# A change to a kernel

A Trainium2 kernel in raw Bass. Each change is traced through the code before it is run; then its result is given, and at the end why.

## The inputs

From the reference program:

~~~python
D_MODEL = 1024
BATCH = 1
SEQ = 256
DEPTH = 2
N_HEADS = 16
HEAD_DIM = D_MODEL // N_HEADS
N_MIXERS = 2
GRID_W = 64
NA_ROWS = 8
NA_COLS = 16
DIL_GROUPS = ((128, 1), (512, 4), (2048, 16))
N_GROUPS = len(DIL_GROUPS)
BAND_BLOCK = 128
D_FF = -(-8 * D_MODEL // (3 * 256)) * 256
RMS_EPS = 1e-6
NEG_INF = -1e30
N_A_LAYERS = (DEPTH + 1) // 2
N_B_LAYERS = DEPTH // 2
DEPTH_2 = 1
CTX_LEN = 256
N_MOD = 6
ADA_SCALE = 0.5
LN_EPS = 1e-5
DN_ALPHA = (2 * DEPTH_2) ** 0.25
DN_BETA = (8 * DEPTH_2) ** -0.25
SSD_HEADS = 8
SSD_HEAD_DIM = 64
SSD_INNER = SSD_HEADS * SSD_HEAD_DIM
SSD_GROUPS = 2
SSD_STATE = 128
SSD_CONV = 3
SSD_CHUNK = 128
SSD_XBC = SSD_INNER + 2 * SSD_GROUPS * SSD_STATE
RWKV_HEADS = 4
RWKV_HEAD_DIM = 64
RWKV_WIDTH = RWKV_HEADS * RWKV_HEAD_DIM
RWKV_DECAY_LORA = 64
RWKV_ICLR_LORA = 64
RWKV_GATE_LORA = 128
RWKV_COLS = 3 * RWKV_WIDTH + 2 * RWKV_DECAY_LORA + 2 * RWKV_ICLR_LORA + RWKV_GATE_LORA
RWKV_LNX_EPS = 64e-5
GLA_HEADS = 4
GLA_KEY_DIM = 32
def setup_inputs(seed=0):
    out = dict(first_inputs(seed))
    for name, value in second_inputs(seed + 1).items():
        if name != "x":
            out[name + "_2"] = value
    return out
def setup_inputs(seed=0):
    import zlib
    import numpy as np
    out = dict(_drawn_inputs(seed))
    spreads = {}
    factors = {'ctx_2': 16.051,
     'c_ctx_2': 5.481,
     'ada_b_2': 2.754,
     'ssd_conv_b_2': 56.67,
     'ssd_dt_bias_2': 37.24,
     'ssd_a_log_2': 30.752,
     'ssd_d_2': 170.854,
     'ssd_norm_w_2': 45.488,
     'rwkv_mu_2': 3.347,
     'rwkv_w0_2': 11.426,
     'rwkv_w2_2': 58.982,
     'rwkv_a0_2': 8.0,
     'rwkv_a2_2': 7.732,
     'rwkv_kk_2': 200.0,
     'rwkv_ka_2': 6.956,
     'rwkv_rk_2': 5.953,
     'rwkv_lnx_w_2': 200.0,
     'rwkv_lnx_b_2': 200.0,
     'gla_gu_2': 17.46,
     'gla_gb_2': 24.003,
     'gla_norm_w_2': 200.0,
     'ln2_b_2': 2.804}
    for name, (base, spread) in spreads.items():
        noise = np.random.default_rng([zlib.crc32(name.encode()), seed]).standard_normal(out[name].shape)
        drawn = base * np.exp(spread * noise) if base else spread * noise
        out[name] = jnp.asarray(drawn.astype(out[name].dtype))
    for name, factor in factors.items():
        out[name] = (out[name] * factor).astype(out[name].dtype)
    return out
~~~

## The kernel

This version passes the check below. Parts that the changes do not touch are left out, as marked.

~~~python
from contextlib import ExitStack
import numpy as np
import concourse.bass as bass
from concourse import mybir
F32 = mybir.dt.float32
F32R = mybir.dt.float32r
I32 = mybir.dt.int32
BF16 = mybir.dt.bfloat16
ALU = mybir.AluOpType
ACT = mybir.ActivationFunctionType
X = mybir.AxisListType.X
P = 128
D = 1024
KC = D // P
SEQ = 256
CTX = 256
NT = SEQ // P
ALL = CTX + SEQ
DEPTH = 2
HEADS = 16
HD = 64
# ... lines 22 to 25 left out
GROUPS = 3
# ... lines 27 to 35 left out
EXPERTS = 64
# ... lines 37 to 100 left out
SECOND_USE = {
    "sd_skip": ("sd_a", 1), "sd_xdt_n": ("sd_u", 1),
    "rk_faded": ("sd_ln", 1),
    "shifted": ("ex_silu", 2 * N_FF), "gl_out": ("ex_chain", 4 * N_FF), "mod2_rows": ("qkv_moved0", 24), "x_rows0": ("mod_rows2", 128), "x_rows1": ("mod_rows3", 128), "x_wrapped": ("na_bias_ready", 4), "rows_first": ("eps_set", 3), "mod_done": ("x_hi", 2), "xr_hi": ("na_scores", 48), "xr_lo": ("na_exp", 32), "picked": ("na_turned", 16), "gates": ("na_pT", 16),
# ... lines 105 to 116 left out
def constants():
# ... lines 118 to 120 left out
    f["ident"] = (p == i)
# ... lines 122 to 128 left out
    for d in range(2):
# ... lines 130 to 138 left out
        for n in range(7):
# ... lines 140 to 146 left out
            f[f"lev{d}_{n}"] = a
# ... lines 148 to 157 left out
    for d in range(2):
        for n in range(7):
            s = 1 << n
            same_blk = p // (2 * s) == i // (2 * s)
            first, second = p % (2 * s) < s, i % (2 * s) >= s
            masks.append(same_blk & (first & second if d == 0 else ~first & ~second))
# ... lines 164 to 179 left out
    for t in range(NT):
# ... lines 181 to 186 left out
        first = np.arange(P)[:, None] < 64
        nd[:, t, SEQ:SEQ + 64] = np.where(first, by4, by16)
        nd[:, t, SEQ + 64:SEQ + 128] = np.where(first, by16, by4)
# ... lines 190 to 193 left out
    return names, {"cst": np.concatenate(parts, 1), "lev_masks": masks, "tri_masks": fm, "rk_masks": blocks,
                   "neg_dist": nd.reshape(P, -1), "na_window": win}
def program(nc, d, out, names):
    ctx = ExitStack()
    sems = {}
    def S(name):
        name = SECOND_USE.get(name, (name, 0))[0]
        if name not in sems:
            sems[name] = ctx.enter_context(nc.semaphore(name))
        return sems[name]
# ... lines 204 to 229 left out
    def bank(b, n=512, off=0):
        return psum[:, b, off:off + n]
# ... lines 232 to 235 left out
    cst = alloc(sum(n for _, n in names.values()))
    x_tok = alloc(NT, D)
    def C(name):
        o, n = names[name]
        return cst[:, o:o + n]
    ident = C("ident")
# ... lines 242 to 264 left out
    x_hi_f, x_hi = both("x_hi", split_at, KC, SEQ)
# ... lines 266 to 269 left out
    hid_hi_f, hid_hi = both("hid_hi", hid_at, 2, 2 * SEQ)
# ... lines 271 to 273 left out
    def split_product(pe, out, lhs, rhs, start, stop, **kw):
        for k, (a, b) in enumerate(((0, 0), (0, 1), (1, 0))):
            ins = pe.matmul(out, lhs[a], rhs[b], start=start and k == 0, stop=stop and k == 2, **kw)
# ... lines 277 to 376 left out
        eng.wait_ge(S("norm_turned"), 4 * 5 + c // 2 + 1)
        scale, shift, o = modT[:, 1, 0, c:c + 1], modT[:, 0, 0, c:c + 1], uT[:, c, CTX:ALL]
        if c % 2 == 0:
            ins = nc.scalar.activation(o, turned_bank(0, c), ACT.Identity, scale=scale, bias=shift)
        else:
            ins = nc.vector.tensor_scalar(o, turned_bank(0, c), scale, shift, ALU.mult, ALU.add)
        ins.then_inc(S("norm_T"), 1)
    def root_table(act):
        act.activation(stat[:, 1, 8:9], rms_eps, ACT.Sqrt)
    def rms_root_act(act):
        k = norm_n["act"]
        for t in range(NT):
            if k:
                act.wait_ge(S("x_added"), NT * (k - 1) + t + 1)
            else:
                act.wait_ge(S("x_in"), 16)
            link(act, "act", act.activation(xn[:, t, :], x_tok[:, t, :], ACT.Square, accum_out=stat[:, 0, 2 + t:3 + t]))
            act.activation(stat[:, 1, 2 + t:3 + t], stat[:, 0, 2 + t:3 + t], ACT.Sqrt, bias=rms_eps, scale=1.0 / D
                           ).then_inc(S("norm_root"), 1)
    def turned_bank(first, c):
        return bank((first + c) % 8, SEQ)
    def by_residue(a):
        return a.rearrange("p (i r) -> p r i", r=4)
    def residues(a):
        return a.rearrange("p (r i) -> p r i", r=4)
    def rms_hi_act(act, gain, first, turned=False):
        k = norm_n["act"]
        norm_n["act"] += 1
        for q in range(4):
            act.wait_ge(S("norm_turned"), 4 * k + q + 1)
            for c in (2 * q, 2 * q + 1):
                o, i = x_hi[:, c, :], turned_bank(first, c)
                if turned:
                    o, i = residues(o), by_residue(i)
                act.activation(o, i, ACT.Copy, scale=gain[:, c:c + 1]).then_inc(S("norm_T"), 1)
    def rms_rows_dve(dve):
        k = norm_n["dve"]
        for t in range(NT):
            dve.wait_ge(S("norm_root"), NT * k + t + 1)
            link(dve, "dve", dve.reciprocal(stat[:, 3, 2 + t:3 + t], stat[:, 1, 2 + t:3 + t]))
            dve.tensor_scalar(xn[:, t, :], x_tok[:, t, :], stat[:, 3, 2 + t:3 + t], None, ALU.mult
                              ).then_inc(S("norm_rows"), 1)
    def rms_lo_dve(dve, gain, first, turned=False):
        k = norm_n["dve"]
        norm_n["dve"] += 1
        for c in range(KC):
            dve.wait_ge(S("norm_T"), KC * k + c + 1)
            o, i, hi = x_lo[:, c, :], turned_bank(first, c), x_hi_f[:, c, :]
# ... lines 425 to 436 stand in the diff
                for c in (2 * q, 2 * q + 1):
# ... lines 438 to 443 stand in the diff
                for t in range(NT):
                    ins = pe.transpose(bank(q, P, (c % 2) * SEQ + t * P),
                                       rows[:, t, :].rearrange("p (i c) -> p c i", c=KC)[:, c, :], ident)
            ins.then_inc(S(done), 1)
    def rows_product(pe, key, parts):
        for i in range(D // 256):
            w = take_split(pe, KC, 256)
            for t in range(NT):
                o = banks(4 + 2 * t, 2)[:, 256 * i:256 * i + 256]
                tok = slice(t * P, (t + 1) * P)
                for c in range(KC):
                    if i == 0 and t == 0 and c in parts:
                        x_part(pe, key, parts.index(c))
                    ins = split_product(pe, o, (x_hi[:, c, tok], x_lo[:, c, tok]), [a[:, c, :] for a in w], c == 0,
                                        c == KC - 1)
                if i == D // 256 - 1:
                    ins.then_inc(S(("rows_first", "item_used")[t]), 1)
            if i < D // 256 - 1:
                ins.then_inc(S("item_used"), 1)
    res_n = {"act": 0, "dve": 0}
    def residual_act(act, item_count):
        k = res_n["act"]
        res_n["act"] += 1
        root_table(act)
        for t in range(NT):
            if t == 0:
                act.wait_ge(*at("rows_first", k + 1))
            else:
                act.wait_ge(S("item_used"), item_count)
            link(act, "act", act.activation(xn[:, t, :], banks(4 + 2 * t, 2), ACT.Square, accum_out=stat[:, 0, t:t + 1]))
            act.activation(stat[:, 1, t:t + 1], stat[:, 0, t:t + 1], ACT.Sqrt, bias=rms_eps, scale=1.0 / D
                           ).then_inc(S("post_root"), 1)
    def residual_dve(dve):
        k = res_n["dve"]
        res_n["dve"] += 1
        dve.wait_ge(S("gain_b"), 16 * (k + 1))
        for t in range(NT):
            dve.wait_ge(S("post_root"), NT * k + t + 1)
            link(dve, "dve", dve.reciprocal(stat[:, 3, t:t + 1], stat[:, 1, t:t + 1]))
            link(dve, "dve", dve.scalar_tensor_tensor(xn[:, t, :], banks(4 + 2 * t, 2), stat[:, 3, t:t + 1], gain_b,
                                                      ALU.mult, ALU.mult))
            dve.tensor_tensor(x_tok[:, t, :], x_tok[:, t, :], xn[:, t, :], ALU.add).then_inc(S("x_added"), 1)
    def experts_sp(sp, n, up, down):
        for w in up(0):
            load(sp, w, KC, 256)
        n0 = sp_items[0]
        for e in range(2):
            for w in up(e + 1):
# ... lines 492 to 504 left out
    def experts_pe(pe, tag, n, late=None):
# ... lines 506 to 511 left out
        def up(e, m, i, static):
            for k in range(2):
# ... lines 514 to 516 left out
                for f in range(2):
                    for c in range(KC):
                        if m + k + f == 0:
                            x_part(pe, tag, c)
                        ins = split_product(pe, bank(k, SEQ, f * SEQ), [a[:, c, f::2] for a in w],
                                            (x_hi[:, c, :], x_lo[:, c, :]), c == 0, c == KC - 1)
                ins.then_inc(S("item_used"), 1)
        def down(e, m, i, parity, first, last):
            w = split_item(m, i, 2, D)
            pe.wait_ge(S("ex_hid"), e + (eb + 1))
            for t, f in ([(0, 0), (0, 1), (1, 0), (1, 1)] if last else [(0, 0), (1, 0), (0, 1), (1, 1)]):
                tok = slice(f * SEQ + t * P, f * SEQ + (t + 1) * P)
                for h in range(2):
                    ins = split_product(pe, bank(4 + 2 * t + h), (hid_hi[:, parity, tok], hid_lo[:, parity, tok]),
                                        [a[:, f, 512 * h:512 * h + 512] for a in w], first and f == 0,
                                        last and f == 1, skip_group_check=True)
# ... lines 533 to 548 left out
    def experts_act(act, tag, n, base, late=None):
# ... lines 550 to 552 left out
        def silu(e, used, first):
            act.wait_ge(S("item_used"), used)
            if not first:
# ... lines 556 to 572 left out
    def experts_dve(dve, tag, n, base, beside=None, late=None):
# ... lines 574 to 577 left out
        def one(e, used, parity):
# ... lines 579 to 583 left out
            dve.tensor_copy(hid_hi[:, parity, :], gate_act).then_inc(S("ex_chain"), 1)
# ... lines 585 to 608 left out
    qT, kT, v_tok = alloc(KC, SEQ), alloc(KC, SEQ), alloc(NT, D)
# ... lines 610 to 619 left out
    dil_qk = [[alloc(GROUPS, 2, SEQ) for _ in range(2)] for _ in range(2)]
    dil_v = [alloc(GROUPS, NT, SEQ) for _ in range(2)]
# ... lines 622 to 624 left out
    dil_pT = alloc(DIL_RING, 2, DIL_W)
    dil_max = alloc(2 * HEADS)
    dil_sum = alloc(2 * HEADS)
    dil_inv = alloc(2 * HEADS)
    xw_hi = both("xw_hi", top[0], KC, P)[1]
    xw_lo = both("xw_lo", top[0] + KC * P, KC, P)[1]
    top[0] += 2 * KC * P
    neg_dist = [mem[:, MEM - 4 * SEQ:][:, 0:DIL_W], hid.rearrange("p a b -> p (a b)")[:, 0:DIL_W]]
    assert top[0] <= split_at
    NA_QKV = 0
    NA_WO = 12
    FF0 = 16
    DIL_QKV = FF0 + 3 * N_FF
    DIL_WO = DIL_QKV + 12 * GROUPS
    FF1 = DIL_WO + 4
    MOD = FF1 + 3 * N_FF
    def moved(eng, m):
        eng.wait_ge(S(f"qkv_moved{m % 2}"), m // 2 + 1)
    NA_ITEMS = [(0, 0), (0, 1), (0, 2), (1, 0), (1, 1), (1, 2), (2, 0), (2, 1), (3, 0), (3, 1), (2, 2), (3, 2)]
    NA_AT = {item: m for m, item in enumerate(NA_ITEMS)}
    PAIRS2 = HEADS
    NA_START = [4, 5, 7, 8, 10, 11, 13, 14, 16, 17, 18, 19, 20, 21, 22, 23]
    NA_VALUES = [max(NA_START[2 * j + 1] + 3, 2 * NA_AT[j // 2, 2] + 2 + j % 2) for j in range(KC)]
    NA_SLOTS = range(NA_VALUES[-1] + 1)
    def heads2(q):
        return q // 4, q // 2 % 2, q % 2
    def na_pe(pe):
        def product(m, half, w):
            o = bank(6 + m % 2, SEQ, half * SEQ)
            hs = slice(half * P, (half + 1) * P)
            for c in range(KC):
                if m + half == 0:
                    x_part(pe, "na", c)
                if NA_ITEMS[m][1] < 2:
                    lhs, rhs = [a[:, c, hs] for a in w], (x_hi[:, c, :], x_lo[:, c, :])
                else:
                    lhs, rhs = (x_hi[:, c, hs], x_lo[:, c, hs]), [a[:, c, :] for a in w]
                ins = split_product(pe, o, lhs, rhs, c == 0, c == KC - 1)
            return ins
        def scores(q):
            hb, hp, t = heads2(q)
            moved(pe, NA_AT[hb, 0])
            moved(pe, NA_AT[hb, 1])
            if q >= 2:
                pe.wait_ge(*at("na_biased", q - 1))
            for x in range(2):
                r = slice(HD * x, HD * x + HD)
                ins = pe.matmul(bank(2 * (q % 2) + x, SEQ), qT[r, 2 * hb + hp, t * P:(t + 1) * P],
# ... lines 673 to 678 stand in the diff
            for x in range(2):
                for kc in range(2):
                    ins = pe.transpose(bank(4, P, (2 * x + kc) * P), na_p[:, q % 2, x, kc * P:(kc + 1) * P], ident)
            ins.then_inc(S("na_turned"), 1)
        def values(j):
            pe.wait_ge(*at("na_pT", 2 * j + 2))
            moved(pe, NA_AT[j // 2, 2])
            if j:
                pe.wait_ge(*at("na_o", j))
            for t in range(NT):
                for kc in range(2):
                    for x in range(2):
                        h = 2 * j + x
                        ins = pe.matmul(bank(5, P, t * P)[HD * x:HD * x + HD, :], v_tok[:, kc, h * HD:(h + 1) * HD],
                                        na_pT[:, (2 * j + t) % PT_RING, 2 * x + kc, :], start=kc == 0, stop=kc == 1)
            ins.then_inc(S("na_pv"), 1)
        for s in NA_SLOTS:
            m, half = divmod(s, 2)
            if m < len(NA_ITEMS):
                if half == 0:
                    w = take_split(pe, KC, 256)
                    if m >= 2:
                        pe.wait_ge(S(f"qkv_moved{m % 2}"), m // 2)
                ins = product(m, half, w)
                if half == 1:
                    ins.then_inc(S("item_used"), 1)
            for j in range(KC):
                if s == NA_VALUES[j]:
                    values(j)
            for q in range(PAIRS2):
                if s == NA_START[q] + 2:
                    turn(q)
                elif s == NA_START[q]:
                    scores(q)
    def na_move(eng, m):
        hb, kind = NA_ITEMS[m]
        eng.wait_ge(S("item_used"), NA_QKV + m + 1)
        src = bank(6 + m % 2).rearrange("p (a b) -> p a b", a=2)
        if kind == 2:
            return v_tok[:, :, 256 * hb:256 * hb + 256], src, 1.0
        return (qT, kT)[kind][:, 2 * hb:2 * hb + 2, :], src, (HD ** -0.5, 1.0)[kind]
    def na_act(act):
        def exp(q):
            act.wait_ge(*at("na_max", q + 1))
            if q >= 2:
                act.wait_ge(*at("na_turned", q - 1))
            for x in range(2):
                u = 2 * q + x
# ... lines 727 to 734 left out
        for s in NA_SLOTS:
# ... lines 736 to 743 left out
            for q in range(PAIRS2):
# ... lines 745 to 748 left out
            if half == 1 and m < len(NA_ITEMS):
# ... lines 750 to 752 left out
                elif m == 5:
                    act.wait_ge(S("na_bias_in"), 16 * 5)
                    act.dma_start(cst[:, P:], d["cst"][:, P:]).then_inc(S("na_bias_in"), 16)
# ... lines 756 to 759 left out
    def na_dve(dve):
# ... lines 761 to 780 left out
        for s in NA_SLOTS:
# ... lines 782 to 785 left out
            for q in range(PAIRS2):
# ... lines 787 to 806 left out
    START = [12, 16, 21, 25, 30, 34, 39, 43, 48, 51, 54, 57, 60, 63, 66, 69]
    VALUES = [max(s + 5, 2 * DIL_AT[q // 4, GROUPS - 1, 2] + 2 + q % 4) for q, s in enumerate(START[:12])] + [72, 72, 73, 74]
    SLOTS2 = range(VALUES[-1] + 1)
    def dil_item(hb, g, kind):
        return DIL_AT[hb, g, kind]
    def dil_pe(pe):
        def product(n, half, w):
            m = 12 + n
            kind = DIL_ITEMS[n][2]
            o = bank(6 + m % 2, SEQ, half * SEQ)
            hs = slice(half * P, (half + 1) * P)
            if DIL_ITEMS[n][1:] == (2, 2):
                if half == 0:
                    hs = slice(HD, HD + P)
                else:
                    if n < 9:
                        pe.wait_ge(*at("x_wrapped", 4))
                    for c in range(KC):
                        ins = split_product(pe, o, (xw_hi[:, c, :], xw_lo[:, c, :]), [a[:, c, :] for a in w], c == 0,
                                            c == KC - 1)
                    return ins
            for c in range(KC):
                if n + half == 0:
                    x_part(pe, "dil", c)
                if kind < 2:
                    lhs, rhs = [a[:, c, hs] for a in w], (x_hi[:, c, :], x_lo[:, c, :])
                else:
                    lhs, rhs = (x_hi[:, c, hs], x_lo[:, c, hs]), [a[:, c, :] for a in w]
                ins = split_product(pe, o, lhs, rhs, c == 0, c == KC - 1)
            return ins
        def scores(q):
            hb, hp, t = heads2(q)
            moved(pe, 12 + dil_item(hb, GROUPS - 1, 0))
            moved(pe, 12 + dil_item(hb, GROUPS - 1, 1))
            if q >= 2:
                pe.wait_ge(*at("dil_biased", 2 * q - 2))
            qt, kt = dil_qk[hb % 2]
            for x in range(2):
                r = slice(HD * x, HD * x + HD)
                pe.matmul(bank(2 * (q % 2) + x, SEQ), qt[r, 0, hp, t * P:(t + 1) * P], kt[r, 0, hp, :], start=True, stop=True)
            for k in range(2):
                for y in range(2):
                    for x in range(2):
                        r, o = slice(HD * x, HD * x + HD), (x + y) % 2
                        own = slice(t * P + HD * o, t * P + HD * o + HD)
                        g = 1 + (k + o) % 2
                        ins = pe.matmul(psum[HD * o:HD * o + HD, 2 * (q % 2) + x, SEQ + HD * k:SEQ + HD * k + HD],
                                        qt[r, g, hp, own], kt[r, g, hp, own], start=True, stop=True)
# ... lines 855 to 860 stand in the diff
            if x and read:
                pe.wait_ge(*at("dil_o", read))
            for j in range(3):
                ins = pe.transpose(bank(4 + x, P, j * P), dil_p[:, x, j * P:(j + 1) * P], ident)
            ins.then_inc(S("dil_turned"), 1)
        def values(q, turns):
            hb, hp, t = heads2(q)
            pe.wait_ge(*at("dil_pT", turns))
            if q:
                pe.wait_ge(*at("dil_o", q))
            moved(pe, 12 + dil_item(hb, GROUPS - 1, 2))
            v = dil_v[hb % 2]
            for j in range(4):
                for x in range(2):
                    e = slice(2 * HD * hp + HD * x, 2 * HD * hp + HD * x + HD)
                    if j < 2:
                        cols_, lhs = slice(0, P), v[:, 0, j, e]
                        rhs = dil_pT[:, q % DIL_RING, x, j * P:(j + 1) * P]
                    else:
                        cols_, lhs = slice(HD * (j - 2), HD * (j - 1)), v[:, j - 1, t, e]
                        rhs = dil_pT[:, q % DIL_RING, x, SEQ + HD * (j - 2):SEQ + HD * (j - 1)]
                    ins = pe.matmul(psum[HD * x:HD * x + HD, 5, DIL_W + cols_.start:DIL_W + cols_.stop], lhs, rhs,
                                    start=j == 0, stop=j >= 2, skip_group_check=True)
            ins.then_inc(S("dil_pv"), 1)
        for s in SLOTS2:
            n, half = divmod(s, 2)
            if n < len(DIL_ITEMS):
                if half == 0:
                    w = take_split(pe, KC, 256)
                    pe.wait_ge(S(f"qkv_moved{n % 2}"), (12 + n) // 2)
                ins = product(n, half, w)
                if half == 1:
                    ins.then_inc(S("item_used"), 1)
            for q in range(PAIRS2):
                if s == VALUES[q]:
                    values(q, sum(s > a + 3 for a in START) + sum(s > a + 4 for a in START))
            for q in range(PAIRS2):
                if s == START[q] + 3:
                    turn(q, 0, 0)
                elif s == START[q] + 4:
                    turn(q, 1, sum(v <= s for v in VALUES))
                elif s == START[q]:
                    scores(q)
    def dil_move(eng, n):
        hb, g, kind = DIL_ITEMS[n]
        m = 12 + n
        eng.wait_ge(S("item_used"), DIL_QKV + n + 1)
        if hb >= 2:
            eng.wait_ge(*at("dil_pv" if kind == 2 else "dil_scores", 4 * (hb - 1)))
        src = bank(6 + m % 2).rearrange("p (a b) -> p a b", a=2)
        if kind < 2:
            yield dil_qk[hb % 2][kind][:, g], src, HD ** -0.5 if kind == 0 else 1.0
# ... lines 913 to 922 left out
    def dil_act(act):
# ... lines 924 to 935 left out
        for s in SLOTS2:
# ... lines 937 to 941 left out
            for q in range(PAIRS2):
# ... lines 943 to 947 left out
            for q in range(PAIRS2):
# ... lines 949 to 957 left out
    def dil_dve(dve):
# ... lines 959 to 977 left out
        for s in SLOTS2:
# ... lines 979 to 983 left out
            for q in range(PAIRS2):
# ... lines 985 to 988 left out
                    biased(q, 0)
                    biased(q, 1)
            if half == 1 and n < len(DIL_ITEMS):
                lo_dve(dve, DIL_QKV + n + HI)
    def o_split_act(act, done, counts, item):
        for k, cs in enumerate((slice(0, 6), slice(6, 8))):
            act.wait_ge(*at(done, counts[k]))
            act.wait_ge(S("item_used"), item)
            act.activation(x_hi[:, cs, :], oT[:, cs, :], ACT.Copy).then_inc(S("x_hi"), 1)
        for n in range(3, 4 + EARLY):
            hi_act(act, item + n)
    def o_split_dve(dve, key, item):
        for k, cs in enumerate((slice(0, 6), slice(6, 8))):
            dve.wait_ge(S("x_hi"), HI_NO[key] + k + 1)
            dve.tensor_tensor(x_lo[:, cs, :], oT[:, cs, :], x_hi_f[:, cs, :], ALU.subtract).then_inc(S("x_split"), 1)
        for n in range(3, 4 + EARLY):
            lo_dve(dve, item + n)
    def gain_load(act, src, k):
        act.dma_start(gain_b, src.to_broadcast([P, D])).then_inc(S("gain_b"), 16)
    def g_row(name, layer):
        return d[name][layer:layer + 1, :]
    def block1_sp(sp):
        sp.wait_ge(S("x_in"), 16)
        W = d["na_w_qkv"][0]
        for hb, kind in NA_ITEMS:
            load(sp, cols(W, 256 * (4 * kind + hb)), KC, 256)
        for i in range(4):
            load(sp, d["na_w_o"][0].rearrange("(c p) n -> p c n", p=P)[:, :, 256 * i:256 * i + 256], KC, 256)
        ffn_sp(sp, 0)
        W = d["dil_w_qkv"][0]
        for n, (hb, g, kind) in enumerate(DIL_ITEMS):
            load(sp, cols(W, 256 * (12 * g + 4 * kind + hb)), KC, 256)
            if 6 <= n < 6 + FILLS:
                fill_sp(sp, n - 6)
        for i in range(4):
            load(sp, d["dil_w_o"][0].rearrange("(c p) n -> p c n", p=P)[:, :, 256 * i:256 * i + 256], KC, 256)
        ffn_sp(sp, 1)
    def fill_sp(sp, e):
        sp.dma_start(y_rows[256 * e:256 * e + 256, :], d["exp_w1_2"][0, e].rearrange("(r a) n -> r (a n)", a=4)
                     ).then_inc(S("y_filled"), 16)
    def ffn_sp(sp, layer):
        def up(e):
            return [d[n][layer].rearrange("(p c) n -> p c n", p=P)[:, :, bass.ds(e * FF_TILE, FF_TILE)]
                    for n in ("ffn_w_gate", "ffn_w_up")]
        def down(e):
            return d["ffn_w_down"][layer].rearrange("(e p c) n -> e p c n", p=P, c=2)[bass.ds(e, 1)].rearrange(
                "e p c n -> (e p) c n")
        experts_sp(sp, N_FF, up, down)
    def block1_pe(pe):
# ... lines 1038 to 1050 stand in the diff
        act.dma_start(x_tok, d["x"][0].rearrange("(t p) c -> p t c", p=P)).then_inc(S("x_in"), 16)
        for k, n in enumerate(("norm_mix_pre", "norm_ffn_pre")):
            act.dma_start(gains[:, 2 * k:2 * k + 2, :], d[n].rearrange("l (p c) -> p l c", p=P)).then_inc(S("consts"), 16)
        act.dma_start(ident, d["cst"][:, 0:P]).then_inc(S("consts"), 16)
        act.wait_ge(S("eps_set"), 3)
        root_table(act)
        rms_root_act(act)
        act.wait_ge(S("consts"), 16 * 3)
        hi_act(act, NA_QKV)
        rms_hi_act(act, gains[:, 0, :], 6)
        hi_act(act, NA_QKV + 1)
        act.dma_start(na_window, d["na_window"]).then_inc(S("na_bias_in"), 16)
        bias_load(act, 0)
        hi_act(act, NA_QKV + EARLY)
        na_act(act)
        o_split_act(act, "na_o", (6, 8), NA_WO)
        residual_act(act, NA_WO + 4)
        rms_root_act(act)
        gain_load(act, g_row("norm_ffn_post", 0), 1)
        rms_hi_act(act, gains[:, 2, :], 0)
        mod1_act(act)
        experts_act(act, "ff0", N_FF, FF0)
        for n in range(EARLY):
            hi_act(act, DIL_QKV + n)
        residual_act(act, DIL_QKV)
        rms_root_act(act)
        for t in range(NT):
            src = d["neg_dist"][:, t * DIL_W:(t + 1) * DIL_W]
            act.dma_start(neg_dist[t], src).then_inc(S("stage_in"), 16)
        gain_load(act, g_row("norm_mix_post", 1), 2)
        rms_hi_act(act, gains[:, 1, :], 6, True)
        hi_act(act, DIL_QKV + EARLY)
        dil_act(act)
        o_split_act(act, "dil_o", (12, 16), DIL_WO)
        residual_act(act, DIL_WO + 4)
        rms_root_act(act)
        gain_load(act, g_row("norm_ffn_post", 1), 3)
        rms_hi_act(act, gains[:, 3, :], 0)
        block2_loads(act)
        experts_act(act, "ff1", N_FF, FF1, ctx_root_act)
        act.wait_ge(S("mod_in"), 16 * 8)
        residual_act(act, MOD)
    def block1_dve(dve):
        dve.memset(rms_eps, RMS_EPS).then_inc(S("eps_set"), 1)
        dve.memset(ln_eps, LN_EPS).then_inc(S("eps_set"), 1)
        dve.memset(lnx_eps, RWKV_LNX_EPS).then_inc(S("eps_set"), 1)
        rms_rows_dve(dve)
        dve.wait_ge(S("consts"), 16 * 3)
        lo_dve(dve, NA_QKV)
# ... lines 1100 to 1123 left out
    def block1_pool(pool):
# ... lines 1125 to 1128 left out
        for dst, src in ((xw_hi, x_hi), (xw_lo, x_lo)):
# ... lines 1130 to 1200 left out
    def mod_pe(pe):
        pe.wait_ge(S("mod_used"), N_ROWS1)
        pe.wait_ge(S("ex_hid"), N_FF)
        for g, (j, v, half) in enumerate(MOD_SUMS):
            if g >= 4:
                pe.wait_ge(*at("mod_done", g - 3))
            for c in range(4):
                ins = pe.transpose(bank(SUM_BANK[g % 4], P, c * P), mod1_acc[:, j, v, 4 * half + c::KC], ident)
# ... lines 1209 to 1233 left out
    def mod2_take(dve, i, m):
        acc2 = mod_acc[MOD_2[m]]
        for q in range(2):
            b, first = (2 * m + q) % 4, N_ROWS1 // 2 if m % 2 == 0 else 0
            dve.wait_ge(*at(f"mod_rows{b}", 32 * i + 16 * (first + m // 2 + 1)))
# ... lines 1239 to 1244 left out
    def mod2_pe(pe):
# ... lines 1246 to 1250 left out
        for n, (j, half) in enumerate(MOD2_COLS):
            pe.wait_ge(*at("mod2_rows", n + 1))
            for c in range(4):
                ins = pe.transpose(bank(SUM_BANK[n], P, c * P), mod_acc[j][:, 4 * half + c::KC], ident)
# ... lines 1255 to 1308 left out
    def mix_in_sp(sp):
        for c0, w, _ in mix_items[:-5]:
            load(sp, cols(d["w_in_2"][0], c0, w), KC, w)
        for n, (c0, w, _) in enumerate(mix_items[-5:]):
# ... lines 1313 to 1448 left out
    def gla_pe(pe):
        first_y = [True]
        def ymm(t, lo, n, lhs, rhs, last=False):
            ins = pe.matmul(bank(5, n, t * 256 + lo), lhs, rhs, start=first_y[0], stop=last, skip_group_check=True)
# ... lines 1453 to 1462 left out
        for dr in range(2):
# ... lines 1464 to 1476 left out
            for t in range(TILES):
                ins = pe.transpose(bank(4, P, t * P), gl_rest[:, t * P:(t + 1) * P], ident)
# ... lines 1479 to 1490 left out
            for n in range(8):
                if n < 7:
                    if n >= 1:
                        pe.wait_ge(S("gl_E_n"), 7 * dr + n)
                    for a, t in enumerate((2, 3)):
                        ins = pe.matmul(bank(0, P, a * P), la[:, t, dr * P:(dr + 1) * P],
                                        C(f"lev{dr}_{n}"), start=True, stop=True)
# ... lines 1498 to 1760 left out
    def ssd_pre_pe(pe, n):
# ... lines 1762 to 1764 left out
        for dr in range(2):
            for n, lhs in enumerate((C(f"cum{dr}"), C(f"rest{dr}"), C("ones"))):
                for t in range(TILES):
                    ins = pe.matmul(bank(4, 8, ((dr * 3 + n) * TILES + t) * 8), lhs, loga[:, t, dr * 8:dr * 8 + 8],
                                    start=True, stop=True)
        ins.then_inc(S("sd_sums"), 1)
    def ssd_turn_pe(pe, t):
# ... lines 1772 to 1775 left out
        for j in range(4):
            pe.transpose(bank(2 * (t % 2), P, j * P), xbcT[:, j, t * P:(t + 1) * P], ident)
        for j in range(2):
            ins = pe.transpose(bank(2 * (t % 2) + 1, P, j * P), xbcT[:, 4 + j, t * P:(t + 1) * P], ident)
# ... lines 1780 to 1854 left out
    def ssd_diag_pe(pe, m):
# ... lines 1856 to 1860 left out
        for h in range(8):
            ins = pe.matmul(bank(5, 64, h * 64), sd_L[:, m % 2, h, :], sd_xdt[:, m % 2, h * 64:(h + 1) * 64],
                            start=dr == 0 and h == 0, stop=dr == 1, skip_group_check=True)
# ... lines 1864 to 1967 left out
    khT, rhT = [alloc(2, ALL) for _ in range(2)], [alloc(2, SEQ) for _ in range(2)]
    btok, ktok = ([alloc(TILES, 256) for _ in range(2)] for _ in range(2))
# ... lines 1970 to 1972 left out
    def blocks_of(n):
        return [alloc(n, 4, HD) for _ in range(2)]
# ... lines 1975 to 1977 left out
    tt, ab, tf = (blocks_of(TILES) for _ in range(3))
    ab_at, tf_at = stage_top + 2 * TILES * 256, stage_top + 4 * TILES * 256
    w1 = [alloc(TILES, 256) for _ in range(2)]
# ... lines 1981 to 1985 left out
    bT = [alloc(2, ALL) for _ in range(2)]
# ... lines 1987 to 2025 left out
    def rwkv_prep_pe(pe):
# ... lines 2027 to 2053 left out
        for t in range(TILES):
            for j in range(2):
                ins = pe.transpose(bank(4 + t // 2, P, (t % 2) * 256 + j * P), rk[:, 4 + j, t * P:(t + 1) * P], ident)
# ... lines 2057 to 2059 left out
        for p2 in range(2):
            for t in range(TILES):
                for x in range(2):
                    j = 4 * t + 2 * p2 + x
                    ins = pe.matmul(bank(6 + p2, P, t * P)[half(x), :], head_inv[:, j:j + 1].to_broadcast([P, HD]), ident, start=True, stop=True)
# ... lines 2065 to 2068 left out
        for dr in range(2):
            lead = names[f"rk_tail{dr}"][0]
            for p2 in range(2):
                for t in range(TILES):
                    ins = pe.matmul(bank(0, 4, ((dr * 2 + p2) * TILES + t) * 4), lw[dr][:, t, p2 * P:(p2 + 1) * P],
                                    cst[:, lead:lead + 4], start=True, stop=True)
# ... lines 2075 to 2083 left out
        for dr in range(2):
            pe.wait_ge(S("rk_bk"), dr + 1)
            for n, (rows, b) in enumerate(((bT, 6), (kd, 4))):
                if dr:
                    pe.wait_ge(S("rk_turned"), n + 1)
                for t in range(TILES):
                    for j in range(2):
                        ins = pe.transpose(bank(b + t // 2, P, (t % 2) * 256 + j * P), rows[dr][:, j, t * P:(t + 1) * P],
                                           ident)
# ... lines 2093 to 2189 left out
    def rwkv_a_pe(pe):
        pe.wait_ge(S("rk_turned"), 4)
        for m, (dr, kind, tp) in enumerate(RK_UNITS):
# ... lines 2193 to 2196 left out
            for tile in range(2):
                t = 2 * tp + tile
                for a in range(2):
                    for c in range(2):
                        for x in range(2):
                            lhs = (bT if kind in ("b", "rb") else kd)[dr][half(x), a, chunk(t, c)]
                            rhs = (khT[dr][half(x), a, chunk(t, c)] if kind in ("b", "k")
                                   else rhT[dr][half(x), a, chunk(t - 2, c)])
                            ins = pe.matmul(psum[half(c), 4 * (m % 2) + x, tile * P + a * HD:tile * P + a * HD + HD],
                                            lhs, rhs, start=True, stop=True)
# ... lines 2207 to 2210 left out
    def rwkv_av_pe(pe, m):
# ... lines 2212 to 2216 left out
        for tile in range(2):
            for h in range(4):
                for c in range(2):
                    lhs, rhs = akm[j % 2][half(c), tile, h, :], v_t[half(c), 2 * tp + tile, HD * h:HD * h + HD]
                    if kind == "k":
                        o = psum[half(c), 2 + w % 2, tile * SEQ + HD * h:tile * SEQ + HD * h + HD]
                        ins = pe.matmul(o, lhs, rhs, start=True, stop=True)
                    else:
                        ins = pe.matmul(y_block(c, tile, h), lhs, rhs, start=dr == 0 and tile == 0 and h == 0, stop=False,
                                        skip_group_check=True)
# ... lines 2227 to 2343 left out
    def rwkv_scan_pe(pe):
# ... lines 2345 to 2352 left out
        for k in range(8):
# ... lines 2354 to 2363 left out
            for dr, (t, c) in enumerate(at_k):
                if t >= 2:
                    for h in range(4):
                        x, a = h % 2, h // 2
                        to = (t - 2) * P + HD * a
                        ins = pe.matmul(psum[half(c), 3 + x, to:to + HD], rhT[dr][half(x), a, chunk(t - 2, c)],
                                        st[dr][half(x), a, :], start=k == 4 and a == 0, stop=k == 7 and a == 1,
                                        skip_group_check=True)
# ... lines 2372 to 2374 left out
                if k < 7:
                    for h in range(4):
                        x, a = h % 2, h // 2
                        ins = pe.matmul(psum[half(x), 5 + dr, HD * a:HD * a + HD], ktok[dr][half(c), t, HD * h:HD * h + HD],
                                        v_t[half(c), t, HD * h:HD * h + HD], start=a == 0, stop=False, skip_group_check=True)
# ... lines 2380 to 2385 left out
            for dr, (t, c) in enumerate(at_k):
                pe.wait_ge(S("rk_uu"), 2 * k + dr + 1)
                if k < 7:
                    for h in range(4):
                        x, a = h % 2, h // 2
                        ins = pe.matmul(psum[half(x), 5 + dr, HD * a:HD * a + HD], btok[dr][half(c), t, HD * h:HD * h + HD],
                                        uu[dr][half(c), HD * h:HD * h + HD], start=False, stop=a == 1, skip_group_check=True)
                    ins.then_inc(S("rk_add"), 1)
            for dr, (t, c) in enumerate(at_k):
                if t >= 2:
                    for h in range(4):
                        ins = pe.matmul(y_block(c, t - 2, h), arb[dr][half(c), t - 2, h, :],
                                        uu[dr][half(c), HD * h:HD * h + HD], start=False, stop=dr == 1 and k == 7,
                                        skip_group_check=True)
# ... lines 2400 to 2476 left out
    def out_turn_pe(pe, k, b):
        if k == 2:
            pe.wait_ge(S("o_T"), 2)
        for j, c in enumerate(OUT_PAIRS[k]):
            for t in range(NT):
                ins = pe.transpose(bank(b, P, j * SEQ + t * P), xn[:, t, c * P:(c + 1) * P], ident)
# ... lines 2483 to 2495 left out
    def out_early_act(act):
# ... lines 2497 to 2500 left out
        for k in range(7):
# ... lines 2502 to 2504 left out
            for i, h in (next(beside, (4, 0)) for _ in range(1 if k < 3 else 2)):
# ... lines 2506 to 2521 left out
    def wo_part(pe, i, t, pairs, first, last):
        w = [a[:, 0, :].rearrange("p (c w) -> p c w", c=KC) for a in (out_hi[i], out_lo[i])]
        o, tok = banks(4 + 2 * t, 2)[:, 256 * i:256 * i + 256], slice(t * P, (t + 1) * P)
        for k in pairs:
            for m, c in enumerate(OUT_PAIRS[k]):
                ins = split_product(pe, o, (y_hi[:, c, tok], y_lo_pair(k)[:, m, tok]), [a[:, c, :] for a in w],
                                    first and i % 2 == 0 and (k, m) == (0, 0), last and m == 1, skip_group_check=True)
# ... lines 2529 to 2637 left out
    def out_ln_act(act):
# ... lines 2639 to 2646 left out
        for c in range(KC):
            act.wait_ge(S("norm_turned"), 4 * 6 + c // 2 + 1)
            act.activation(aT[:, c, :], turned_bank(ROUTER_BANK, c), ACT.Identity, scale=modT[:, 4, 0, c:c + 1],
                           bias=modT[:, 3, 0, c:c + 1]).then_inc(S("norm_T"), 1)
    ROUTER_BANK = 3
# ... lines 2652 to 2768 left out
    def shared_down_pe(pe):
        pe.wait_ge(*at("sh_down_in", 16))
        pe.wait_ge(*at("sh_hid", 1))
        for f in range(2):
            for t in range(NT):
                for h in range(2):
                    ins = pe.matmul(bank(4 + 2 * t + h), sh_hid[:, f * SEQ + t * P:f * SEQ + (t + 1) * P],
                                    w_down[1][0][:, f, 512 * h:512 * h + 512], start=f == 0, stop=f == 1,
                                    skip_group_check=True)
# ... lines 2778 to 2800 left out
    def turn_places_pe(pe):
# ... lines 2802 to 2804 left out
        for t in range(NT):
            pe.transpose(psum[0:EXPERTS, 7, t * P:(t + 1) * P], gate[:, t, :], ident)
            ins = pe.transpose(psum[0:EXPERTS, 7, SEQ + t * P:SEQ + (t + 1) * P], place[:, t, :], ident)
        ins.then_inc(S("places_turned"), 1)
    def spare_end_pe(pe):
# ... lines 2810 to 2812 left out
        for n, rhs in enumerate((C("cum0"), ident)):
# ... lines 2814 to 2827 left out
    def rank_dve(dve):
# ... lines 2829 to 2840 left out
        end, first = spare_n[0:EXPERTS, 2:3], spare_n[0:EXPERTS, 3:4]
# ... lines 2842 to 2844 left out
        link(dve, "dve", dve.tensor_tensor(first, end, a, ALU.subtract))
# ... lines 2846 to 2849 left out
        link(dve, "dve", dve.tensor_scalar(less, no, first, None, ALU.is_ge))
        link(dve, "dve", dve.scalar_tensor_tensor(of, no, end, less, ALU.is_lt, ALU.mult))
        link(dve, "dve", dve.tensor_scalar(less, no, first, -1.0, ALU.subtract, ALU.subtract))
# ... lines 2853 to 2962 left out
    def gather_pe(pe, b, u):
# ... lines 2964 to 2971 left out
        if b >= 2:
            for i in range(2):
                for x in range(2):
                    ins = pe.transpose(bank((3, 2)[u % 2], P, 256 * i + P * x),
                                       x_in_rows[q][x].rearrange("p (i c) -> p c i", c=KC)[:, 2 * u + i, :], ident)
# ... lines 2977 to 3002 left out
    def loaded(k, name, n):
        if PAIRS[k][0] == "spare":
            return at("spare_" + name, n * sum(kind == "spare" for kind, _ in PAIRS[:k + 1]))
        return at(f"{name}{k % 2}", n * sum(kind == "own" for kind, _ in PAIRS[k % 2:k + 1:2]))
    def moe_pe(pe):
# ... lines 3008 to 3027 left out
        for k in range(len(PAIRS)):
# ... lines 3029 to 3051 left out
            for f in range(2):
                ins = pe.transpose(bank(1, P, f * P), hid_tok[:, f::2], ident)
# ... lines 3054 to 3127 left out
        y_dve(dve, len(PAIRS) - 1)
        for r in range(3):
            for t in range(NT):
                add_taken(dve, r, t)
        for t in range(NT):
            add_taken(dve, 3, t)
            for h in range(2):
                link(dve, "dve", dve.bn_stats(stat[:, 2, 12 * t + 6 * h:12 * t + 6 * h + 6],
                                              x_tok[:, t, 512 * h:512 * h + 512]))
            dve.bn_aggr(stat[:, 0, 2 * t:2 * t + 2], stat[:, 2, 12 * t:12 * t + 12]).then_inc(S("row_var"), 1)
    def take_pool(pool):
        pool.wait_ge(*at("row8_at", 1))
        pool.wait_ge(*at("x_gathered", 4 * BATCHES))
        pool.wait_ge(*at("mx_up", 46))
        for r in range(4):
            if r == 0:
                for q in range(2):
                    pool.wait_ge(*at(f"y_out{q}", 16 * 2))
                    pool.wait_ge(S(f"y_put{q}"), 16 * 21)
            elif r == 1:
                y_put(pool, len(PAIRS) - 2)
            elif r == 2:
                y_put(pool, len(PAIRS) - 1)
                pool.wait_ge(S("y_put0"), 16 * 22)
                pool.wait_ge(*at("mx_y", 47))
            elif r == 3:
                pool.wait_ge(S("y_put1"), 16 * 22)
            rows = (SPARES + EXPERTS - (4, 4, 2, 0)[r]) * OWN
            for t in range(NT):
                for n, dst in round_of(r, t):
                    pool.indirect_dma_start(dst, None, y_rows[0:rows, :],
                                            bass.IndirectOffsetOnAxis(ap=row8_at[:, t, n:n + 1], axis=0),
                                            bounds_check=rows - 1, oob_is_err=False
                                            ).then_inc(S(taken_done(r, t)), 16)
    def add_taken(dve, r, t):
        if t == 0 or r in (0, 3):
            dve.wait_ge(*at(taken_done(r, t), 16 * (2 if r in (0, 3) else 4)))
        for n, y_t in round_of(r, t):
            link(dve, "dve", dve.scalar_tensor_tensor(x_tok[:, t, :], y_t, gate8[:, t, n:n + 1], x_tok[:, t, :], ALU.mult,
                                                      ALU.add))
    def block2_sp(sp):
        mix_in_sp(sp)
        sp.wait_ge(S("sd_diag"), 4)
        for i in range(4):
            q = ITEM_SLOT[W_OUT + i]
            sp.dma_start(ring[:, q, :].rearrange("p (c w) -> p c w", c=KC),
                         d["w_out_2"][0].rearrange("(c p) n -> p c n", p=P)[:, :, 256 * i:256 * i + 256]
                         ).then_inc(S(f"slot_loaded{q}"), 16)
# ... lines 3176 to 3181 stand in the diff
        rwkv_prep_pe(pe)
        rwkv_a_pe(pe)
# ... lines 3184 to 3190 stand in the diff
        shared_down_pe(pe)
        moe_pe(pe)
    def block2_act(act):
        ctx_out_act(act)
        x_root_act(act)
        norm_n["act"] += 1
        for c in range(0, KC, 2):
            x_out(act, c)
        mixed_act(act)
        rwkv_prep_act(act)
        rwkv_a_act(act)
        rwkv_levels_act(act)
        out_early_act(act)
        rwkv_end_act(act)
        wo_act(act)
        out_ln_act(act)
        rows_hi_act(act)
        router_act(act)
        shared_act(act)
        act.wait_ge(*at("sh_hid", 1))
        ln_load(act, 1)
        moe_act(act)
        last_ln_act(act)
    def block2_dve(dve):
        x_rows_dve(dve)
        for c in range(1, KC, 2):
            x_out(dve, c)
        mixed_dve(dve)
        rwkv_prep_dve(dve)
        rwkv_a_dve(dve)
        rwkv_levels_dve(dve)
        rwkv_scan_dve(dve)
        rwkv_end_dve(dve)
        wo_dve(dve)
        out_ln_dve(dve, g1_b)
        rows_lo_dve(dve)
        router_dve(dve)
        shared_dve(dve)
        rank_dve(dve)
        moe_dve(dve)
        last_ln_dve(dve)
    def block2_pool(pool):
        mixed_pool(pool)
        rwkv_prep_pool(pool)
        ssd_norm_pool(pool)
        rwkv_levels_pool(pool)
        out_early_pool(pool)
        moe_pool(pool)
        take_pool(pool)
    with ctx:
        block = ctx.enter_context(nc.Block())
        @block.sync
        def _(sp):
# ... lines 3244 to 3251 left out
        def _(pe):
# ... lines 3253 to 3255 left out
        def _(act):
# ... lines 3257 to 3259 left out
        def _(dve):
# ... lines 3261 to 3263 left out
        def _(pool):
# ... lines 3265 to 3313 left out
~~~

## The check

Each version is built for the chip and then run in the instruction-level simulator with its race detector on. The run must end, and the outputs must be finite and agree with the reference within bounds. A version can fail by a data race, a semaphore race, a deadlock, NaN or inf, wrong values, a read of memory that it has not written, or a refusal by the build. The simulator fills memory that was never written with NaN and refuses most reads of bytes that still belong to an earlier tile. The race detector takes semaphore waits and drains, with what follows from them, as order. Queue order serves between TensorE's matmuls and transposes, except in the row-tile case below; on another engine it does not order a compute instruction's write after an earlier compute instruction's read, whatever the distance. It also counts as data races, when nothing orders them, two engines on one PSUM bank and 32-partition quadrant, reads included; two matmuls from different row tiles of one tiling mode into one bank and quadrant; and two Pool instructions in which different Q7 cores both read or both write the same 16 partitions, the cores being counted from each operand's start partition. A wait on an engine's compute instruction covers its earlier compute instructions. Most reads of SBUF or PSUM bytes last written under another tensor's name are refused, padding included.

## Change 1, to the kernel above

~~~diff
--- before.py
+++ after.py
@@ -425,12 +425,14 @@
             if turned:
                 o, i, hi = residues(o), by_residue(i), residues(hi)
             dve.scalar_tensor_tensor(o, i, gain[:, c:c + 1], hi, ALU.mult, ALU.subtract).then_inc(S("x_split"), 1)
-    def rms_turn_pe(pe, first):
+    def rms_turn_pe(pe, first, between=None):
         k = norm_n["pe"]
         norm_n["pe"] += 1
         if k > RMS_NORMS:
             pe.wait_ge(S("norm_T"), KC * k)
         for t in range(NT):
+            if t and between:
+                between()
             pe.wait_ge(S("norm_rows"), NT * k + t + 1)
             rows = xn[:, t, :].rearrange("p (i c) -> p c i", c=KC)
             for q in range(4):
@@ -438,6 +440,11 @@
                     ins = pe.transpose(turned_bank(first, c)[:, t * P:(t + 1) * P], rows[:, c, :], ident)
                 if t == NT - 1:
                     ins.then_inc(S("norm_turned"), 1)
+    def fill_pe(pe, out, lhs, rhs, n):
+        for _ in range(n):
+            pe.matmul(out, lhs, rhs, start=True, stop=True, skip_group_check=True)
+    def fill_x_pe(pe, b, n):
+        fill_pe(pe, bank(b), x_hi[:, 0, 0:P], x_hi[:, 0:2, :].rearrange("p c s -> p (c s)"), n)
     def turn_pe(pe, rows, done):
         for q in range(4):
             for c in (2 * q, 2 * q + 1):
@@ -673,6 +680,8 @@
                                 kT[r, 2 * hb + hp, :], start=True, stop=True)
             ins.then_inc(S("na_scores"), 1)
         def turn(q):
+            if q == PAIRS2 - 1:
+                fill_pe(pe, bank(6), kT[:, 0, 0:P], kT[:, 0:2, :].rearrange("p c s -> p (c s)"), 3)
             pe.wait_ge(*at("na_scaled", q + 1))
             if q:
                 pe.wait_ge(*at("na_pT", q))
@@ -855,6 +864,8 @@
             ins.then_inc(S("dil_scores"), 1)
         def turn(q, x, read):
             u = 2 * q + x
+            if u == 0:
+                fill_x_pe(pe, 5, 6)
             pe.wait_ge(*at("dil_scaled", u + 1))
             if q:
                 pe.wait_ge(*at("dil_pT", u - 1))
@@ -1038,13 +1049,18 @@
         pe.wait_ge(S("consts"), 16 * 3)
         rms_turn_pe(pe, 6)
         na_pe(pe)
+        fill_pe(pe, bank(6), kT[:, 0, 0:P], kT[:, 0:2, :].rearrange("p c s -> p (c s)"), 3)
         rows_product(pe, "wo0", (0, 6))
+        fill_x_pe(pe, 0, 12)
         rms_turn_pe(pe, 0)
         experts_pe(pe, "ff0", N_FF, mod_pe)
         pe.wait_ge(*at("mod_done", MOD_DONE))
+        fill_x_pe(pe, 0, 12)
         rms_turn_pe(pe, 6)
         dil_pe(pe)
+        fill_pe(pe, bank(0), dil_qk[0][0][:, 0, 0, 0:P], dil_qk[0][0][:, 0, :, :].rearrange("p c s -> p (c s)"), 3)
         rows_product(pe, "wo1", (0, 6))
+        fill_x_pe(pe, 0, 12)
         rms_turn_pe(pe, 0)
         experts_pe(pe, "ff1", N_FF, mod2_pe)
     def block1_act(act):
@@ -3176,6 +3192,8 @@
         moe_sp(sp)
     def block2_pe(pe):
         ctx_turn_pe(pe)
+        pe.wait_ge(S("x_added"), NT * 3 + 1)
+        fill_pe(pe, bank(4), hid_hi[:, 0, 0:P], hid_hi[:, 0, :], 12)
         rms_turn_pe(pe, 0)
         pe.wait_ge(S("norm_T"), KC * 6)
         mixed_pe(pe)
@@ -3184,7 +3202,9 @@
         rwkv_levels_pe(pe)
         rwkv_scan_pe(pe)
         wo_pe(pe)
-        rms_turn_pe(pe, ROUTER_BANK)
+        fill_y = bank(0, SEQ, SEQ), hid_hi[:, 0, 0:P], hid_hi[:, 0, 0:SEQ]
+        fill_pe(pe, *fill_y, 24)
+        rms_turn_pe(pe, ROUTER_BANK, lambda: fill_pe(pe, *fill_y, 18))
         router_pe(pe)
         shared_pe(pe)
         rank_pe(pe)
~~~

### Trace

1. Hunks in order.
- `rms_turn_pe` gains `between`, called once, before the t=1 wait on `norm_rows`.
- `fill_pe` and `fill_x_pe` are new. They issue start/stop matmuls that increment nothing. The x form reads `x_hi[:,0,0:P]` and `x_hi[:,0:2,:]` (2·256 = 512 columns).
- `na_pe.turn(15)`: 3 fills into bank 6 from `kT`.
- `dil_pe.turn(0,0)`: 6 fills into bank 5 from `x_hi`.
- `block1_pe`: `kT` fills into bank 6 after `na_pe`; `x_hi` fills into bank 0 after `wo0`, after `mod_done` and after `wo1`; `dil_qk` fills into bank 0 after `dil_pe`.
- `block2_pe`, first: a wait `x_added >= 7`, then 12 fills into bank 4 from `hid_hi`.
- `block2_pe`, second: 24 fills, then 18 in `between`, into bank 0 columns 256:512 from `hid_hi`.

2. Legality. Each fill has K=128, M=128, N=512 or 256, so its output is one bank at most. `x_hi` and `hid_hi` are already matmul operands in `split_product`, and `kT` and `dil_qk` in the scores. The shape of `dil_qk[0][0]` is (GROUPS, 2, SEQ), so `[:,0,:,:]` gives 512 columns. Lhs and rhs of each fill come from one tensor and share a dtype. The view `p c s -> p (c s)` is contiguous. Every operand is acceptable to TensorE.

3. Bank 6 in `turn(15)`. Is a move still reading it? NA item m goes to bank 6+m%2, so the last bank 6 item is m=10, produced at slots 20 and 21. NA_START[15]=23, so turn(15) runs at s=25. NA_VALUES[4] = max(17+3, 2·10+2) = 22, and `values(4)` does `moved(pe, NA_AT[2,2])`, which is `qkv_moved0 >= 6`. That runs on PE three slots earlier, and it is the count for m=10. Bank 6 has no later user before slot 25, and that wait orders the fill after its last reader.

4. `kT` in the same fills. Chunks 0 and 1 are hb=0, item m=1, and `scores(0)` at s=4 waits `moved(pe, NA_AT[0,1])`. Both chunks come from that one move. No printed line rewrites them before `rows_product`. Whether `oT` shares the space is in left-out lines, so only printed lines count here. The second group, after `na_pe`, targets bank 6 again. `rows_product` writes bank 6 for t=1 afterwards with start at c==0, and PE matmuls start and complete in program order, so no fill value survives.

5. Bank 0 after `wo0`. Its last contents are scores q=14 (2·(14%2)=0). `turn(14)` waits `na_scaled >= 15` and turn(15) waits 16, both downstream of the biased read that `na_biased` counts. The `wo0` output uses banks 4 to 7, so `residual_act` and `residual_dve` do not touch bank 0 while fills run. `x_hi` chunks 0 and 1 belong to the first o-split part, awaited by `x_part`. The next writer is `rms_hi_act`, which waits `norm_turned`. PE increments that after the fills, and a wait on it covers earlier PE instructions. The write-after-read is ordered.

6. Bank 0 after ff0. The fills stand behind `pe.wait_ge(*at("mod_done", MOD_DONE))`. The following `rms_turn_pe(pe, 6)` writes bank (6+2)%8 = 0 behind the same wait. ACT and DVE readers of the up products are covered by `mod_pe`'s `ex_hid >= N_FF`. Banks 4 to 7, still being read by the residual, are not touched. `x_hi` holds the ff0 input until the dil norm writes it, again after `norm_turned`.

7. Bank 5 in `turn(0,0)` at s=15. The previous content is `turned_bank(6,7)` = (6+7)%8 = 5, read by ACT for hi and DVE for lo. `product(0,0)` calls `x_part(pe,"dil",c)` for c=0..7, and `x_split` for c=7 follows both reads. The first dil transposes into bank 5 come at START[0]+4=16. `values` writes columns 384:512 with start at j==0, so bits set by a fill are cleared before accumulation. The guard `u == 0` holds once only.

8. Bank 0 after `dil_pe`. The last scores there are q=14, at s=66. `turn(15,1)` waits `dil_scaled >= 32`, after the biased reads of pair 14. The skewed scores use K=64 row tiles, while the fill is a full 128-row matmul, not a row tile of that mode. `dil_qk[0]` was last written for hb=2. The scores of q=8..11 read the same `[.,0,hp,.]` chunks after `moved`, and the remaining moves, for hb=3, go to `dil_qk[1]`. No printed writer follows before `wo1`. The fills after `wo1` repeat step 5 with `x_hi` and bank 0.

9. The new wait `x_added >= 7`. `residual_dve` adds 2 per call over four calls, giving 8, and 7 is t=0 of the last. Can it deadlock? `rms_turn_pe` already needs `norm_rows` for x, which depends on both adds, and the last residual needs only `item_used` and `post_root`, produced before this point. A single engine increments `x_added` in the printed code. At 7 the banks 4 and 5 of t=0 have been read by the ACT Square (ahead of `post_root`) and by the DVE `scalar_tensor_tensor`, linked ahead of the add. Bank 4 is free of residual readers. `ctx_turn_pe` is left out; its use of bank 4 would itself have had to be held behind this residual. The later `norm_T` wait inside `rms_turn_pe` for k=5 covers its readers only after the fill.

10. `hid_hi` at that place. Parity 0 was last written by `dve.tensor_copy(hid_hi[:, parity, :], gate_act)`, and PE waits `ex_hid` before its down products. Does ACT or a DMA overwrite those bytes meanwhile? `block2_loads` is issued before the ff1 experts, when `hid_hi` is live. `uT` and the mixing buffers have left-out addresses. No printed line places them over `hid_at`.

11. The router fills. `wo_part` writes banks 4 to 7. Bank 0 columns 256:512 are outside `turned_bank(3,5)`, which is bank 0 columns 0:256. The t=0 transposes put columns 0:128 there, then `between` runs 18 fills. A start clears bits, not data, so the transpose values stay, and the t=1 transposes do not accumulate. A concurrent reader would be a collision, but `norm_turned` is incremented only at t=NT-1, so no router reader has started. PE has already waited `norm_T >= 48`, so moving fills ahead of that repeated wait loses nothing. Earlier readers of bank 0 from the scan or `out_turn_pe` have left-out bank numbers; `wo_part` reads `y_hi` and `y_lo`, which such readers produce.

12. `hid_hi` so late in block 2. Are its bytes still written under that name, and could the shared or router loads be landing there? Most of the rwkv, output and weight placements are left out. The printed `neg_dist[1]` uses `hid`, not `hid_hi`, and the printed `top[0] <= split_at` keeps block 1 allocations below the split region. The question stays without a printed contradiction, and remains the main exposure.

13. Weighing. Bank reuse closes everywhere with a printed wait or PE order, and no semaphore count shifts. The riskiest new access is the late `hid_hi` read beside bank 0's live lower half. The bank side closes with `if t == NT - 1: ins.then_inc(S("norm_turned"), 1)`, while the memory side rests on unseen placement. The forecast is a pass, with a race or a refused stale read on `hid_hi` as the likeliest alternative.

Verdict before the run: it passes the check (chance of passing: 69 in 100).

### Result

The version read memory that it had not written, or went out of bounds.

~~~text
RuntimeError: Attempt to read data for sbuf tensor hid_hi_61 (id: 18) accessed memory that's potentially conflicting with
  - mem_49 (line 208, 
~~~

## Trying a fix

Step 12 named this exposure, step 10 its earlier twin: `hid_hi_61` (id 18) is the stale read, `mem_49` the conflicting tensor. The message is cut after line 208, so the call is unnamed; the `fill_y` line is likely. Both fills get a lasting operand: `ident`.

~~~diff
--- before.py
+++ after.py
@@ -3194,5 +3194,5 @@
         ctx_turn_pe(pe)
         pe.wait_ge(S("x_added"), NT * 3 + 1)
-        fill_pe(pe, bank(4), hid_hi[:, 0, 0:P], hid_hi[:, 0, :], 12)
+        fill_pe(pe, bank(4, P), ident, ident, 12)
         rms_turn_pe(pe, 0)
         pe.wait_ge(S("norm_T"), KC * 6)
@@ -3203,5 +3203,5 @@
         rwkv_scan_pe(pe)
         wo_pe(pe)
-        fill_y = bank(0, SEQ, SEQ), hid_hi[:, 0, 0:P], hid_hi[:, 0, 0:SEQ]
+        fill_y = bank(0, P, SEQ), ident, ident
         fill_pe(pe, *fill_y, 24)
         rms_turn_pe(pe, ROUTER_BANK, lambda: fill_pe(pe, *fill_y, 18))
~~~

`ident` is loaded once behind `consts`, lies outside the later load of `cst[:, P:]`, and is read by the transposes beside both fills, so no stale name remains. Outputs shrink to 128 columns in the same banks, and no count moves. The remaining risk is a collision in bank 4 with a reader after the left-out `ctx_turn_pe`, or in bank 0 after `wo_pe`, which the refused read could have hidden. Chance of passing: 80 in 100.

The patched version passed the check.

The run confirms that with both `hid_hi` fills on `ident` no stale read remains, and neither feared collision, in bank 4 or bank 0, appeared; the patched version was not run on a chip. It cures the fault and keeps every fill and count; the outputs of the two groups shrink from 512 and 256 columns to 128. Naming `fill_y` rested on left-out lines.

## Why change 1 failed

The rule is in the check's text: most reads of SBUF or PSUM bytes last written under another tensor's name are refused. Before the change the printed reads of `hid_hi` were the `down` products, which wait on `ex_hid` and so follow the experts' own write. The fills in `block2_pe` are the only reads of `hid_hi` that the change adds, and the message names that tensor and `mem_49`.

A chip would likely not be harmed (not run). The Trainium skill's PSUM page says that a `first_mm` matmul, which a fill with `start=True` is, clears bits, not data. The early fill's products in bank 4 columns 0:256 are overwritten by the transposes into `turned_bank(0, 4)` before those columns are read. The late fill's products go to bank 0 columns 256:512, while `turned_bank` for that bank uses columns 0:256. TensorE has no SBUF write port, so foreign bytes would only make discarded numbers.

The trace in hindsight. Step 13 went wrong. Step 12 asked the right question and left it open with "The question stays without a printed contradiction", and step 13 then forecast a pass.

The printed lines show `hid_hi` as a separate name placed by address with `both("hid_hi", hid_at, 2, 2 * SEQ)`, its one printed writer being the experts' `tensor_copy`. They also show region reuse as this kernel's habit: `ab_at, tf_at = stage_top + ...`, and `neg_dist[1]` over `hid`. That called for a lower chance, though the overlapping write itself is not printed.

Step 12 also set `neg_dist[1]` aside because it "uses `hid`, not `hid_hi`", which compares names and not addresses; the load of `neg_dist` in any case precedes the ff1 experts' write of `hid_hi`, so it is not the conflicting write. Step 10 leaves the same placement open for the early read, and the patched version takes that read away too, so its run does not settle it.

Step 9 says that the last residual "needs only `item_used` and `post_root`". The printed code also waits on `rows_first`, `gain_b` and `mod_in`, though the patched version keeps the `x_added` wait and ended without a deadlock. Step 13 says that bank reuse closes "everywhere with a printed wait or PE order", while steps 9 and 11 leave readers of banks 4 and 0 to lines left out. The bank arithmetic in steps 3, 7 and 8 recounts correctly.

To carry over. When a change adds a read of a buffer, check that the bytes were last written under that tensor's own name. A buffer that is placed by address and dead since an earlier phase is suspect, even though the result is thrown away.
